# A change to a kernel

A Trainium2 kernel in raw Bass. Each change is traced through the code before it is run; then its result is given, and at the end why.

## The inputs

From the reference program:

~~~python
D_MODEL = 1024
BATCH = 1
SEQ = 1024
DEPTH = 2
CONV_WIDTH = D_MODEL // 2
CONV_HEADS = 8
CONV_K = 3
POOL_WIDTH = D_MODEL // 2
POOL_WINDOWS = (2, 4, 8, 16)
POOL_GROUPS = len(POOL_WINDOWS)
POOL_GROUP_DIM = POOL_WIDTH // POOL_GROUPS
MIX_WIDTH = CONV_WIDTH + POOL_WIDTH
IN_COLS = 4 * CONV_WIDTH + 2 * POOL_WIDTH
NORM_EPS = 1e-6
DEPTH_2 = 1
CHUNK = 64
Q_BLOCK = 128
GMLP_BLOCK = 128
A_GROUPS = 4
A_GDIM = 64
A_WIDTH = A_GROUPS * A_GDIM
B_HEADS = 4
B_QK_DIM = 64
B_V_DIM = 2 * B_QK_DIM
B_WIDTH = B_HEADS * B_V_DIM
C_HEADS = 4
C_HEAD_DIM = 64
C_WIDTH = C_HEADS * C_HEAD_DIM
IDX_HEADS = 8
IDX_DIM = 32
TOPK_MAX = 256
MIX_WIDTH_2 = A_WIDTH + B_WIDTH + C_WIDTH
FFN_HIDDEN = -(-8 * D_MODEL // (3 * 256)) * 256
OFF_A_U = 0
OFF_A_V = OFF_A_U + A_WIDTH
OFF_B_Q = OFF_A_V + A_WIDTH
OFF_B_K = OFF_B_Q + B_HEADS * 2 * B_QK_DIM
OFF_B_V = OFF_B_K + B_HEADS * 2 * B_QK_DIM
OFF_C_Q = OFF_B_V + B_WIDTH
OFF_C_K = OFF_C_Q + C_WIDTH
OFF_C_V = OFF_C_K + C_WIDTH
def setup_inputs(seed=0):
    out = dict(first_inputs(seed))
    for name, value in second_inputs(seed + 1).items():
        if name != "x":
            out[name + "_2"] = value
    return out
def setup_inputs(seed=0):
    import zlib
    import numpy as np
    out = dict(_drawn_inputs(seed))
    spreads = {}
    factors = {'gmlp_b_s_2': 3.404,
     'gmlp_ln_g_2': 7.49,
     'gmlp_ln_b_2': 37.571,
     'lam_q1_2': 4.993,
     'lam_k1_2': 3.666,
     'lam_k2_2': 3.278,
     'diff_subln_g_2': 5.303,
     'ln1_b_2': 2.675,
     'ln2_b_2': 2.84}
    for name, (base, spread) in spreads.items():
        noise = np.random.default_rng([zlib.crc32(name.encode()), seed]).standard_normal(out[name].shape)
        drawn = base * np.exp(spread * noise) if base else spread * noise
        out[name] = jnp.asarray(drawn.astype(out[name].dtype))
    for name, factor in factors.items():
        out[name] = (out[name] * factor).astype(out[name].dtype)
    return out
~~~

## The kernel

This version passes the check below. Parts that the changes do not touch are left out, as marked.

~~~python
import math
from contextlib import ExitStack, contextmanager
import concourse.bass as bass
from concourse import mybir
FP32 = mybir.dt.float32
FP32R = mybir.dt.float32r
INT32 = mybir.dt.int32
BF16 = mybir.dt.bfloat16
ALU = mybir.AluOpType
ACT = mybir.ActivationFunctionType
AX = mybir.AxisListType
P = 128
D = 1024
T = 1024
KT = D // P
TT = T // P
HALF = 512
LAYERS = 2
CW = D // 2
CB = CW // P
# ... lines 21 to 24 left out
P1_ROLES = 6
SPLIT = 4
P1_LOOP = 2 * P1_ROLES
P1_UNITS = P1_ROLES * CB + P1_ROLES
ROLE_AT = [r * CW for r in (0, 2, 1, 3, 4, 5)]
ROLE_ORDER = (0, 1, 2, 4, 3, 5)
HALF_ORDER = ((4, 5, 0, 1, 2, 3), (4, 1, 0, 2, 3, 5))
AG, AD = 4, 64
A_W = AG * AD
BH, BQK, BV = 4, 64, 128
# ... lines 35 to 48 left out
FB = FFN // P
# ... lines 50 to 53 left out
FG = 6
GROUPS = [FB % FG] + [FG] * (FB // FG)
# ... lines 56 to 96 left out
    def did(self, instruction):
        instruction.then_inc(self.sem, 1)
        self.n += 1
        self.eng.wait_ge(self.sem, self.n + self.off)
# ... lines 101 to 107 left out
def loop(eng, count, tally=None, per=0):
    start = tally.n if tally else 0
    with eng.Fori(0, count) as i:
        if tally:
            tally.off = i * per
        yield i
    if tally:
        assert tally.n - start == per, (tally.n - start, per)
        tally.n, tally.off = start + per * count, 0
def build(nc, x, c, w_ada, b_ada, g_pre, w_in, w_conv, w_pool, pool_scale, w_out, g_post,
# ... lines 118 to 125 left out
    x_mid = nc.dram_tensor("x_mid", [P, KT, T], FP32).ap()
    w_ada_v = w_ada.rearrange("l (p t) n -> l p t n", t=KT)
    with ExitStack() as ctx:
        def sb(name, shape, dt=FP32):
            return ctx.enter_context(nc.sbuf_tensor(name, shape, dt))
        def sem(name):
            return ctx.enter_context(nc.semaphore(name))
        with ExitStack() as inner:
            act_hi = inner.enter_context(nc.sbuf_tensor("act_hi", [P, KT, T], FP32R))
            act_lo = inner.enter_context(nc.sbuf_tensor("act_lo", [P, KT, T], FP32R))
        act_region = sb("act_region", [P, 2 * KT, T])
# ... lines 137 to 139 left out
        ones = sb("ones", [P, P])
        params_wpool = sb("params_wpool", [P, 2, P])
        params, wpool_now = params_wpool[:, 0, :], params_wpool[:, 1, :]
        c_nat = params_wpool[:].rearrange("p a d -> p (a d)")
        params2 = sb("params2", [P, P])
        c_col = sb("c_col", [P, KT])
# ... lines 146 to 150 left out
        win_fix = sb("win_fix", [P, CB, 16])
# ... lines 152 to 218 left out
        lam_rows = w_region[:, 5, 0:4 * BQK].rearrange("p (a d) -> p a d", a=4)
        lam = sb("lam", [P, 2])
# ... lines 221 to 241 left out
        late_piece, late_sum = [sq, sq_sum], sq_odd
        ada_sum, shift_sum = conv, u_buf
        x_junk = [u_buf[:], gate_buf[:], gp_buf[:], sq[:], sq_odd[:], win_a[:, PAD:], win_b[:, PAD:], cu[:, TAPS - 1:]]
        bank = [ctx.enter_context(nc.psum_tensor(f"pair{i}", [P, T], FP32)) for i in range(4)]
        scale_cols, shift_cols = bank[0][:, 256:256 + KT], bank[3][:, 0:KT]
        raw_loaded = [sem(f"raw_loaded{s}") for s in range(2)]
        hi_ready, lo_ready, unit_done = sem("hi_ready"), sem("lo_ready"), sem("unit_done")
        par_loaded, small_loaded = sem("par_loaded"), sem("small_loaded")
        x_tile = [sem(f"x_tile{t}") for t in range(TT)]
        scale_loaded = [sem(f"scale_loaded{t}") for t in range(KT)]
        shift_loaded = x_tile
        c_loaded, x_squared, mod_ready = sem("c_loaded"), sem("x_squared"), sem("mod_ready")
        ada_used, ada_col = sem("ada_used"), sem("ada_col")
        const_ready, id_ready = sem("const_ready"), sem("id_ready")
        par_T, par_ready, xT_done, xT_ready = sem("par_T"), sem("par_ready"), sem("xT_done"), sem("xT_ready")
        silu_c, turn_half = sem("silu_c"), sem("turn_half")
        s_hi, s_lo = sem("s_hi"), sem("s_lo")
        t_ready = sem("t_ready")
        u_copied, c_used, b_used, gate_done, p_copied, gp_done = (
# ... lines 261 to 264 left out
        xsq_ready, p_half, gp_half = sem("xsq_ready"), sem("p_half"), sem("gp_half")
        diag_ready, rstd_spread = sem("diag_ready"), sem("rstd_spread")
        diag2_ready, rstd2_spread = sem("diag2_ready"), sem("rstd2_spread")
        late_loaded = [sem(f"late_loaded{n}") for n in range(2)]
        late_used, late_col, late_taken = sem("late_used"), sem("late_col"), sem("late_taken")
        x_even, x_odd, y_scaled = sem("x_even"), sem("x_odd"), sem("y_scaled")
# ... lines 271 to 281 left out
        ROW_PSCALE = ROW_CONV + LAYERS * TAPS * CB
        N_ROWS = ROW_PSCALE + LAYERS * CB
# ... lines 284 to 287 left out
        UL = P1_UNITS + 2 * KT
# ... lines 289 to 291 left out
        U_FFN = U_OUT2 + 2 * KT
        U_GROUP = [U_FFN + sum(2 * n + KT for n in GROUPS[:g]) + (SPLIT if g else 0) for g in range(len(GROUPS))]
        U_LAST = U_GROUP[-1] + 2 * GROUPS[-1]
# ... lines 295 to 297 left out
        N_ROWS2 = ROW2_SUB + 1
# ... lines 299 to 327 left out
        def half(a):
            return slice(a * HALF, (a + 1) * HALF)
# ... lines 330 to 340 left out
        def x_here(t):
            if t < TT // 2:
                return x_tile[t], 16
            return scale_loaded[2 * (t - TT // 2)], 32
# ... lines 345 to 347 left out
            return o_ss[:, t, c_:c_ + 1]
        SUM_1, SUM_2, NEG_MEAN, RSTD = range(4)
# ... lines 350 to 357 stand in the diff
            for t in range(TT // 2):
                sp.dma_start(yT[:, t, :], x[0, t * P:(t + 1) * P, :]).then_inc(x_tile[t], 16)
            for t in range(KT):
                sp.dma_start(act_region[:, t, :], w_ada_v[0, :, t, D:2 * D]).then_inc(scale_loaded[t], 16)
            def load(u, slot, src):
                sp.wait_ge(hi_ready, 1 + u)
                sp.wait_ge(lo_ready, 1 + u)
# ... lines 365 to 369 left out
            for l in range(LAYERS):
                for q in range(P1_LOOP):
                    if l == 0 and q == 1:
                        for t in range(KT):
                            if t < TT // 2:
                                sp.wait_ge(x_tile[t], 16)
                            sp.dma_start(act_region[:, KT + t, :], w_ada_v[0, :, t, 0:D]).then_inc(shift_loaded[t], 16)
# ... lines 377 to 383 stand in the diff
                    load_in(l, l * UL + q, q % 2, 0, HALF_ORDER[q // P1_ROLES][q % P1_ROLES])
                with loop(sp, CB - 1) as j:
                    for q, r in enumerate(ROLE_ORDER):
                        load_in(l, l * UL + P1_LOOP + P1_ROLES * j + q, q % 2, j + 1, r)
                for n in range(2 * KT):
                    load_out(l, n)
                    if l == LAYERS - 1 and n in (KT + 1, KT + 3):
                        s_ = (n - KT - 1) // 2
                        sp.wait_ge(y_conv, 1 + CB * LAYERS)
# ... lines 393 to 402 stand in the diff
              .then_inc(raw_loaded[0], 16)
            load(U_IDX + 1, 1, w_in_2v[:, :, OFF_I_Q:OFF_I_Q + P])
            sp.wait_ge(x_even, KT // 2 * 2 * LAYERS)
            sp.wait_ge(x_odd, KT // 2 * 2 * LAYERS)
            sp.dma_start(x_mid[:, :, half(1)], xT[:, :, half(1)]).then_inc(x_kept, 16)
            load(U_IDX + 2, 0, w_in_2v[:, :, OFF_I_Q + P:OFF_I_K])
            def unit_load(n):
                u = U_PROJ + n
                sp.wait_ge(hi_ready, 1 + u)
                if n < 2:
                    sp.wait_ge(lo_ready, 1 + u)
# ... lines 414 to 482 left out
        def _(pool):
# ... lines 484 to 486 left out
            own.did(g.affine_select(out=identity[:], in_=identity[:], compare_op=ALU.not_equal, fill=1.0,
                                    base=0, pattern=[[-1, P]], channel_multiplier=1))
# ... lines 489 to 589 left out
        def _(act):
# ... lines 591 to 625 left out
            def hi_next(base, j, per, r):
                act.wait_ge(unit_done, 1 + base + per * j + r + 2)
                s_ = (base + r) % 2
                act.wait_ge(raw_loaded[s_], j * (8 * per) + 16 * ((base + r) // 2 + 2))
                A(w_hi[s_][:], w_raw[s_][:], ACT.Copy).then_inc(hi_ready, 1)
# ... lines 631 to 633 left out
            def in_hi(l, a, ks):
                for k in ks:
                    act.wait_ge(t_ready, (2 * l + a) * KT + k + 1)
                    A(act_hi[:, k, half(a)], yT[:, k, half(a)], ACT.Identity, bias=mod[:, l, k:k + 1]).then_inc(s_hi, 1)
            def y_hi(l, a, ks):
                for k in ks:
                    if a == 0:
                        if k == 0:
                            act.wait_ge(turn_half, (CB - 1) * (l + 1))
                            act.wait_ge(y_conv, 1 + CB * l + CB)
                        if k >= CB:
                            act.wait_ge(y_pool, 1 + CB * l + k - CB + 1)
                    A(act_hi[:, k, half(a)], yT[:, k, half(a)], ACT.Copy).then_inc(s_hi, 1)
# ... lines 647 to 664 left out
            def role(l, j, r, split=False):
                n = CB * l + j
                if r == 0:
                    act.wait_ge(c_used, 1 + n)
                    A(u_buf[:], bank[0][:], ACT.Copy).then_inc(u_copied, 1)
                if r == 3:
                    act.wait_ge(y_conv, 1 + n)
                    A(gate_buf[:], bank[3][:], ACT.Silu).then_inc(gate_done, 1)
                if r == 4:
                    act.wait_ge(mixed, 1 + n)
                    A(wpool_now, wpool_sb[:, bass.ds(CB * l + j, 1), :].rearrange("p a d -> p (a d)"),
                      ACT.Copy).then_inc(wpool_ready, 1)
                    act.wait_ge(pooled, 1 + n)
                    if split:
                        A(p_buf[:, PAD + HALF:], bank[0][:, half(1)], ACT.Copy).then_inc(p_copied, 1)
                    else:
                        A(p_buf[:, PAD:], bank[0][:], ACT.Copy).then_inc(p_copied, 1)
                if r == 5:
                    act.wait_ge(y_pool, 1 + n)
                    if split:
                        act.wait_ge(gp_half, 2 * l + 1)
                        A(gp_buf[:, half(0)], gp_buf[:, half(0)], ACT.Silu).then_inc(gp_half, 1)
                        A(gp_buf[:, half(1)], bank[1][:, half(1)], ACT.Silu).then_inc(gp_done, 1)
                    else:
                        A(gp_buf[:], bank[1][:], ACT.Silu).then_inc(gp_done, 1)
            def p_first(l):
                act.wait_ge(unit_done, 2 + l * UL + 1)
                act.wait_ge(pooled, 1 + CB * l)
                A(p_buf[:, PAD:PAD + HALF], bank[0][:, half(1)], ACT.Copy).then_inc(p_half, 1)
            def gp_first(l):
                act.wait_ge(unit_done, 2 + l * UL + 2)
                act.wait_ge(y_pool, 1 + CB * l)
                A(gp_buf[:, half(0)], bank[1][:, half(1)], ACT.Copy).then_inc(gp_half, 1)
            for r in range(2):
                act.wait_ge(raw_loaded[r], 16)
                A(w_hi[r][:], w_raw[r][:], ACT.Copy).then_inc(hi_ready, 1)
            act.wait_ge(mod_ready, 1)
            in_hi(0, 0, range(KT))
            token_squares(range(TT // 2, TT))
            for l in range(LAYERS):
                base, out0 = l * UL, l * UL + P1_UNITS
                for q in range(P1_ROLES):
# ... lines 707 to 713 stand in the diff
                    if q == 1:
                        gp_first(l)
                    if l == 0 and q in (3, 4):
                        in_hi(0, 1, range(4 * (q - 3), 4 * (q - 2)))
                    if l and q == 0:
                        root(3, 1)
                    if l and q in (1, 2):
                        x_squares(1, range(4 * (q - 1), 4 * q))
# ... lines 722 to 740 stand in the diff
                own.did(A(table[:], ones[:, 0:1], ACT.Sqrt))
                for d in range(KT):
                    hi_at(out0 + d + 2)
                    o_taken(l, 0, d)
                    if d < 2:
                        y_hi(l, 1, range(4 * d, 4 * d + 4))
                for d in range(KT):
# ... lines 748 to 754 left out
                        root(2, 0)
                    if l == 0 and d in (4, 5):
# ... lines 757 to 762 stand in the diff
                            .then_inc(vw_hi_done, 1)
            def b_leave(t):
                if t == 0:
                    act.wait_ge(x_kept, 16)
# ... lines 767 to 785 left out
            act.wait_ge(unit_done, 1 + U_IDX + 2 + 2)
            A(proj[:, S_IQ + 1, :], bank[1][:], ACT.Copy).then_inc(iq_copied, 1)
            act.wait_ge(raw_loaded[U_PROJ % 2 ^ 1], 16 * ((U_PROJ + 1) // 2 + 1))
            A(w_hi[(U_PROJ + 1) % 2][:], w_raw[(U_PROJ + 1) % 2][:], ACT.Copy).then_inc(hi_ready, 1)
# ... lines 790 to 1021 left out
        def _(dve):
            v = nc.vector
            own = Tally(dve, dve_own)
            for s_ in (c_used, y_conv, pooled, y_pool, f_mul, late_taken):
                dve.sem_inc(s_, 1)
            dve.sem_inc(lo_ready, 2)
# ... lines 1028 to 1039 left out
            def token_rooted(a, between=None):
                dve.wait_ge(x_squared, (a + 1) * TT // 2)
                r = rstd_col[:, tiles(a)]
                own.did(v.tensor_scalar(r, r, 1.0 / D, RMS_EPS, ALU.mult, ALU.add))
                v.reciprocal(r, r).then_inc(var_ready, 1)
                if between:
                    between()
# ... lines 1047 to 1053 stand in the diff
                own.did(v.tensor_scalar(r, bank[3][:, a * HALF:a * HALF + TT // 2], 1.0 / D, RMS_EPS,
                                        ALU.mult, ALU.add))
# ... lines 1056 to 1088 stand in the diff
                                    ALU.add))
            def pre(l):
                own.did(v.scalar_tensor_tensor(pre_gain[:, l], mod[:, l, KT:2 * KT], 1.0,
                                               params[:, ROW_G_PRE + l * KT:ROW_G_PRE + (l + 1) * KT],
                                               ALU.add, ALU.mult))
            def post(l):
# ... lines 1095 to 1106 stand in the diff
                    .then_inc(lo_ready, 1)
            def lo_next(base, j, per, r):
                dve.wait_ge(hi_ready, 1 + base + per * j + r + 4)
                s_ = (base + r) % 2
                v.tensor_tensor(w_lo[s_][:], w_raw[s_][:], f32(w_hi[s_][:]), ALU.subtract)\
                    .then_inc(lo_ready, 1)
# ... lines 1113 to 1117 left out
            def in_lo(l, a, ks):
                for k in ks:
                    dve.wait_ge(s_hi, (4 * l + a) * KT + k + 1)
                    v.scalar_tensor_tensor(act_lo[:, k, half(a)], yT[:, k, half(a)], mod[:, l, k:k + 1],
                                           f32(act_hi[:, k, half(a)]), ALU.add, ALU.subtract).then_inc(s_lo, 1)
            def y_lo(l, a, ks):
                for k in ks:
                    dve.wait_ge(s_hi, (4 * l + 2 + a) * KT + k + 1)
                    v.tensor_tensor(act_lo[:, k, half(a)], yT[:, k, half(a)], f32(act_hi[:, k, half(a)]), ALU.subtract)\
                        .then_inc(s_lo, 1)
            def y_normed(l, a, ks):
                dve.wait_ge(rstd_spread, 2 + ((1, 3), (5, 6))[l][a])
                dve.wait_ge(o_copied, (2 * l + a + 1) * KT)
                for k in ks:
# ... lines 1132 to 1135 left out
                    else:
                        own.did(i)
                        v.tensor_tensor(xT[:, k, half(a)], xT[:, k, half(a)], yT[:, k, half(a)], ALU.add)\
                            .then_inc(x_even, 1)
            def x_lo(a, ks):
                for k in ks:
# ... lines 1142 to 1148 stand in the diff
                if r == 1:
                    dve.wait_ge(u_copied, n + 1)
                    v.tensor_tensor(cu[:, TAPS - 1:], bank[1][:], u_buf[:], ALU.mult).then_inc(c_used, 1)
                    dve.wait_ge(c_used, 1 + n + 1)
                    tap = ROW_CONV + l * TAPS * CB
# ... lines 1154 to 1179 left out
                if r == 5:
                    dve.wait_ge(gp_done, 1 + n + 1)
                    dve.wait_ge(mixed, 1 + n + 1)
                    v.scalar_tensor_tensor(yT[:, bass.ds(CB + j, 1), :].rearrange("p a t -> p (a t)"), bank[2][:],
                                           col(ROW_PSCALE + l * CB), gp_buf[:], ALU.mult, ALU.mult)\
                        .then_inc(y_pool, 1)
                    if l == 0:
                        dve.wait_ge(late_col, j + 2)
# ... lines 1188 to 1197 stand in the diff
            v.tensor_tensor(mod_all[:, 0:KT], shift_cols, params[:, ROW_B_ADA:ROW_B_ADA + KT], ALU.add)\
             .then_inc(mod_ready, 1)
            dve.wait_ge(mod_ready, 1)
            in_lo(0, 0, range(KT))
            for l in range(LAYERS):
                base, out0 = l * UL, l * UL + P1_UNITS
                if l == 0:
                    for q in range(P1_ROLES):
                        if q == 0:
                            turned_x(range(4, 6))
                        lo_at(base + q + 2)
                        if q == 0:
                            token_rooted(1, lambda: turned_x(range(6, TT)))
                        if q == 1:
                            in_scale(0, 1, range(4))
                        if q == 2:
# ... lines 1214 to 1219 stand in the diff
                    y_normed(0, 1, range(2))
                    lo_at(base + 3)
                    y_normed(0, 1, range(2, 6))
                    lo_at(base + 4)
                    y_normed(0, 1, range(6, KT))
                    lo_at(base + 5)
                    rooted(4, 1)
                    in_scale(1, 1, range(2))
# ... lines 1228 to 1251 stand in the diff
                        y_lo(l, 1, range(4 * d, 4 * d + 4))
                for d in range(KT):
                    lo_at(out0 + KT + d + 2)
# ... lines 1255 to 1298 left out
            for n, (i, a, w, hh) in enumerate(ROUNDS):
                sc = score[:, sel_at(i) + a:sel_at(i) + a + w]
                for g in range(4):
# ... lines 1302 to 1304 left out
                    if h == 0:
                        x_ = v.tensor_scalar(sc, r, index_w[:, i, h:h + 1], None, ALU.mult)
                    else:
                        x_ = v.scalar_tensor_tensor(sc, r, index_w[:, i, h:h + 1], sc, ALU.mult, ALU.add)
# ... lines 1309 to 1687 left out
        def _(pe):
            mm = nc.tensor.matmul
            pe.sem_inc(mixed, 1)
# ... lines 1691 to 1704 left out
            tr(bank[0][:, HALF:HALF + N_ROWS2], params2_raw[0:N_ROWS2, :],
               identity[0:N_ROWS2, 0:N_ROWS2]).then_inc(par_T, 1)
            def columns(src, out):
                for k in range(KT):
                    i = mm(out[:, k:k + 1], src[:, k * P:(k + 1) * P], ones[:, 0:1], start=True, stop=True)
                return i
            def token_cols(src, o, a, first, last):
                for t in range(TT // 2):
                    i_ = mm(o[:, a * HALF + t:a * HALF + t + 1], src[:, a * HALF + t * P:a * HALF + (t + 1) * P],
                            ones[:, 0:1], start=first and t == 0, stop=last and t == TT // 2 - 1)
                return i_
            def spread(a, n):
                pe.wait_ge(diag_ready, n)
# ... lines 1718 to 1737 stand in the diff
                pe.wait_ge(hi_ready, 1 + u + 2)
                pe.wait_ge(lo_ready, 1 + u + 2)
                for k in range(kt):
                    if split is not None:
                        pe.wait_ge(sems[0], split + k + 1)
                        pe.wait_ge(sems[1], split + k + 1)
                    for w, a in ((w_hi, hi), (w_hi, lo), (w_lo, hi)):
# ... lines 1745 to 1748 left out
                i.then_inc(unit_done, 1)
            def half_product(u, b, a, wait_split=None, order=range(KT), hi=act_hi, lo=act_lo, between=None, tokens=None):
                pe.wait_ge(hi_ready, 1 + u + 2)
                pe.wait_ge(lo_ready, 1 + u + 2)
                o = bank[b][:, half(a)]
                tokens = half(a if tokens is None else tokens)
                for k in order:
                    if wait_split:
                        wait_split(k)
                    if between and k == KT // 2:
                        between()
                    for w, x_ in ((w_hi, hi), (w_hi, lo), (w_lo, hi)):
# ... lines 1761 to 1766 stand in the diff
            def by_halves(u, slot, pair):
                pe.wait_ge(hi_ready, 1 + u + 2)
                pe.wait_ge(lo_ready, 1 + u + 2)
                for h in range(2):
                    for k in range(KT):
                        for w, a in ((w_hi, act_hi), (w_hi, act_lo), (w_lo, act_hi)):
                            i = mm(bank[pair][:, half(h)], w[slot][:, k, :], a[:, k, half(h)],
                                   start=(k == 0 and w is w_hi and a is act_hi), stop=(k == KT - 1 and w is w_lo))
                    i.then_inc(unit_done if h else turn_half, 1)
            def mixing(l, j):
# ... lines 1777 to 1784 left out
                if l == 0:
                    pe.wait_ge(late_used, (j + 1) * KT)
                    pe.wait_ge(gate_done, 1 + n + 1)
                    columns(late_sum, bank[3]).then_inc(late_col, 1)
            def input_turn(l, j):
# ... lines 1790 to 1792 left out
                pe.wait_ge(gp_done, 1 + n)
# ... lines 1794 to 1819 left out
            for l in range(LAYERS):
                base, out0 = l * UL, l * UL + P1_UNITS
                for q, r in enumerate(HALF_ORDER[0]):
# ... lines 1823 to 1837 left out
                    half_product(base + q, r % SPLIT, r // SPLIT, (lambda k: split_at(4 * l * KT, k)) if q == 0 else None,
                                 between=chain_step, tokens=0)
# ... lines 1840 to 1843 left out
                    if l and q == 2:
                        x_stat(1, 0)
# ... lines 1846 to 1851 stand in the diff
                        pe.wait_ge(gp_half, 2 * l + 1)
                    if r == 0:
                        pe.wait_ge(p_copied, 1 + CB * l + 1)
                    if r == 5:
                        pe.wait_ge(c_used, 1 + CB * l + 1)
                    half_product(base + P1_ROLES + q, r % SPLIT, 1,
                                 (lambda k: split_at((4 * l + 1) * KT, k)) if q == 0 else None)
                mixing(l, 0)
# ... lines 1860 to 1867 stand in the diff
                pe.wait_ge(y_pool, 1 + CB * l + CB)
                pe.wait_ge(gate_done, 1 + CB * l + CB)
                if l == 0:
                    pe.wait_ge(late_taken, 1 + CB)
# ... lines 1872 to 1887 left out
            def v_chunk(n, between=(), middle=None):
# ... lines 1889 to 1894 left out
                for k in range(KT):
# ... lines 1896 to 1902 left out
                    for c_, (x_, w) in enumerate(((act_hi, vw_hi), (act_lo, vw_hi), (act_hi, vw_lo))):
                        i_ = mm(o, x_[:, k, t * P:(t + 1) * P], w[:, k, :], start=(k == 0 and c_ == 0),
# ... lines 1905 to 1910 left out
            def index_round(n):
                i, a, w, hh = ROUNDS[n]
                if n == 0:
                    pe.wait_ge(iq_copied, 2)
                    pe.wait_ge(ik_copied, 5)
                    for t in range(TT):
                        i_ = tr(bank[3][:, t * 64:(t + 1) * 64], index_tmp[:, t * P:(t + 1) * P], identity[0:64, 0:64])
# ... lines 1918 to 1925 left out
            def unit(n, pair, between=()):
# ... lines 1927 to 1929 left out
                for k in range(KT):
                    for w, a in ((w_hi, act_hi), (w_hi, act_lo), (w_lo, act_hi)):
                        for h in range(2):
                            i_ = mm(bank[pair][:, h * HALF:(h + 1) * HALF], w[u % 2][:, k, :],
# ... lines 1934 to 1960 left out
            for g in range(AG):
                i_ = tr(bank[2][:, g * P:(g + 1) * P], ws_raw[:, g, :], identity[:])
# ... lines 1963 to 2001 left out
            def turn(item, k):
# ... lines 2003 to 2009 left out
                for t in range(i + 1):
                    i_ = tr(bank[2][:, t * P:(t + 1) * P], prob[item % 3][k][:, t * P:(t + 1) * P], identity[:])
                i_.then_inc(pT_done, 1)
            def values(item, k):
# ... lines 2014 to 2020 left out
                for t in range(i + 1):
# ... lines 2022 to 2026 left out
                    i_ = mm(o, probT[g % 2][:, t * P:(t + 1) * P], w, start=(t == 0), stop=(t == i))
                i_.then_inc(pv_done, 1)
            def c_turn(i):
# ... lines 2030 to 2032 left out
                for b in range(2):
                    i_ = tr(cT_bank[:, b, :], c_nat[:, b * P:(b + 1) * P], identity[:])
# ... lines 2035 to 2055 left out
            def o_turn(a):
                pe.wait_ge(ob_normed, a + 1)
                for h in range(BH):
# ... lines 2059 to 2062 left out
                    for n in range(TT // 2):
                        i_ = tr(bank[2 + h % 2][:, half(h // 2)][:, n * P:(n + 1) * P],
# ... lines 2065 to 2070 left out
            def x1_split(a, k):
                pe.wait_ge(s_hi, SP_X1 + a * KT + k + 1)
                pe.wait_ge(s_lo, SP_X1 + a * KT + k + 1)
# ... lines 2074 to 2078 left out
            def ln_variance(a):
                pe.wait_ge(sq2_added, (a + 1) * (KT - 1))
                for t in range(TT // 2):
                    i_ = mm(bank[3][:, a * HALF + t:a * HALF + t + 1], sum2[:, a * HALF + t * P:a * HALF + (t + 1) * P],
                            ones[:, 0:1], start=t == 0, stop=t == TT // 2 - 1)
                i_.then_inc(var_mm, 1)
            def ln_spread(a):
                pe.wait_ge(diag2_ready, a + 1)
                mm(bank[2][:, half(a)], ones[:], rstd2_diag[:, half(a)], start=True, stop=True).then_inc(rstd2_spread, 1)
# ... lines 2088 to 2106 left out
            for q in range(SPLIT):
# ... lines 2108 to 2111 left out
                half_product(U_FFN + q, q, 0, (lambda k: x1_split(0, k)) if q == 0 else None,
                             between=(lambda: ln_spread(1)) if q == 3 else None)
                if q == 0:
# ... lines 2115 to 2122 stand in the diff
                    ug, first = ug + SPLIT, SPLIT // 2
                with loop(pe, n - first) as j:
# ... lines 2125 to 2128 left out
                if g < len(GROUPS) - 1:
                    with loop(pe, KT // 2) as j:
                        for r in range(2):
                            pe.wait_ge(acc_added, 1 + g * KT + 2 * j + r)
# ... lines 2133 to 2135 left out
            def f_split(k):
                pe.wait_ge(f_hi_done, F_AT[-1] + k + 1)
                pe.wait_ge(f_lo_done, F_AT[-1] + k + 1)
            def turn_rows(o, t, ks):
                for k in ks:
                    i_ = tr(o[:, k * P:(k + 1) * P], z[:, k, t * P:(t + 1) * P], identity[:])
                return i_
            A_DONE = 2 + len(GROUPS) * KT
            def out_turn(t):
                pe.wait_ge(acc_added, A_DONE)
                if t >= 2:
                    pe.wait_ge(out_copied, t - 1)
                turn_rows(bank[t % 2], t, range(KT)).then_inc(outT_done, 1)
# ... lines 2149 to 2156 stand in the diff
                    if a and d == 5:
                        pe.wait_ge(acc_added, A_DONE + KT // 2)
                        for i in range(TT // 2):
# ... lines 2160 to 2162 left out
            pe.wait_ge(acc_added, A_DONE + KT - 1)
            for i in range(3):
                turn_rows(bank[i], TT // 2 + i, range(KT // 2, KT - 1))
            pe.wait_ge(acc_added, A_DONE + KT)
# ... lines 2167 to 2185 left out
~~~

## The check

Each version is built for the chip and then run in the instruction-level simulator with its race detector on. The run must end, and the outputs must be finite and agree with the reference within bounds. A version can fail by a data race, a semaphore race, a deadlock, NaN or inf, wrong values, a read of memory that it has not written, or a refusal by the build. The simulator fills memory that was never written with NaN and refuses most reads of bytes that still belong to an earlier tile.

## Change 1, to the kernel above

~~~diff
--- before.py
+++ after.py
@@ -350,8 +350,8 @@
         g_row, b_row = sq2, sum2
         ON_POOL = (0, 1, 2, 4)
         ADA_EARLY = 2
-        SHIFT_ON_PE = 6
-        LATE_ROLE = (0, 0, 1, 1, 2, 2, 3, 3)
+        SCALE_ON_PE, SHIFT_ON_PE = 6, 5
+        FIRST_LATE = {1: (2, 3), 3: (4, 5), 4: (6, 7)}
         block = ctx.enter_context(nc.Block())
         @block.sync
         def _(sp):
@@ -377,7 +377,10 @@
                     if l == 0 and q == 2:
                         for t in range(TT // 2, TT):
                             i = 2 * (t - TT // 2)
-                            sp.wait_ge(ada_used, i + 2)
+                            if i < SCALE_ON_PE:
+                                sp.wait_ge(ada_used, i + 2)
+                            else:
+                                sp.wait_ge(ada_col, 1)
                             sp.dma_start(x_tile_rows(t), x[0, t * P:(t + 1) * P, :].rearrange("p (a c) -> p a c", a=2))\
                               .then_inc(scale_loaded[i], 16)
                         sp.dma_start(wpool_sb[:], w_pool.rearrange("l g c d -> c (l g) d")).then_inc(small_loaded, 16)
@@ -393,10 +396,6 @@
                         sp.wait_ge(y_pool, 1 + CB * LAYERS)
                         sp.dma_start(vw_raw[:, 4 * s_:4 * s_ + 4, :],
                                      w_in_2v[:, 4 * s_:4 * s_ + 4, OFF_B_V:OFF_B_V + HALF]).then_inc(vw_loaded[s_], 16)
-                    if l == LAYERS - 1 and n == KT + 5:
-                        sp.wait_ge(x_even, KT // 2 * (2 * l + 1))
-                        sp.wait_ge(x_odd, KT // 2 * (2 * l + 1))
-                        sp.dma_start(x_mid[:, :, half(0)], xT[:, :, half(0)]).then_inc(x_kept, 16)
             sp.wait_ge(hi_ready, 1 + U_IDX)
             sp.wait_ge(lo_ready, 1 + U_IDX)
             sp.dma_start(w_raw[0][:, :, 0:IN_W - OFF_I_K], w_in_2v[:, :, OFF_I_K:IN_W])\
@@ -707,7 +706,7 @@
                     hi_at(base + q + 2)
                     if l == 0 and q == 0:
                         root(0, 1)
-                        act.wait_ge(par_ready, 1)
+                        act.wait_ge(par_ready, 2)
                         A(lam[:], lam[:], ACT.Exp).then_inc(lam_exp, 1)
                     if q == 0:
                         p_first(l)
@@ -722,19 +721,24 @@
                     if l and q == 3:
                         root(4, 1)
                     if l and q == 4:
-                        in_hi(1, 1, range(5))
+                        in_hi(1, 1, range(3))
                     if l and q == 5:
-                        in_hi(1, 1, range(5, KT))
+                        in_hi(1, 1, range(3, KT))
                 if l == 0:
                     act.wait_ge(small_loaded, 16)
                 for q, r in enumerate(HALF_ORDER[1]):
                     hi_at(base + P1_ROLES + q + 2)
                     role(l, 0, r, split=True)
-                with loop(act, CB - 1) as j:
+                with loop(act, CB - 2) as j:
                     for q, r in enumerate(ROLE_ORDER):
                         hi_next(base + P1_LOOP, j, P1_ROLES, q)
                         role(l, j + 1, r)
-                y_hi(l, 0, range(KT))
+                for q, r in enumerate(ROLE_ORDER):
+                    if q == P1_ROLES - 1:
+                        y_hi(l, 0, range(KT - 1))
+                    hi_next(base + P1_LOOP, CB - 2, P1_ROLES, q)
+                    role(l, CB - 1, r)
+                y_hi(l, 0, range(KT - 1, KT))
                 if l == 0:
                     act.wait_ge(late_used, 4 * KT)
                     act.wait_ge(late_col, 1 + CB)
@@ -757,6 +761,8 @@
                         in_hi(1, 0, range(4 * (d - 4), 4 * (d - 3)))
                     if l and d in (1, 2):
                         x_hi(0, range(4 * (d - 1), 4 * d))
+                    if l and d == 2:
+                        act.dma_start(x_mid[:, :, half(0)], xT[:, :, half(0)]).then_inc(x_kept, 16)
                     if l and d in (5, 6):
                         act.wait_ge(vw_loaded[d - 5], 16)
                         A(vw_hi[:, 4 * (d - 5):4 * (d - 4), :], vw_raw[:, 4 * (d - 5):4 * (d - 4), :], ACT.Copy)\
@@ -1047,7 +1053,6 @@
                 dve.wait_ge(rstd_ready, a + 1)
                 dve.wait_ge(const_ready, 1)
                 diagonal(a)
-            token_rooted(0)
             def rooted(chain, a):
                 dve.wait_ge(stat_done, chain)
                 r = rstd_col[:, tiles(a)]
@@ -1056,33 +1061,39 @@
                 v.reciprocal(r, r).then_inc(var_ready, 1)
                 dve.wait_ge(rstd_ready, chain + 2)
                 diagonal(a)
-            dve.wait_ge(par_T, 1)
-            own.did(v.tensor_copy(params[:, 0:N_ROWS], bank[0][:, 0:N_ROWS]))
-            own.did(v.tensor_copy(params2[:, 0:N_ROWS2], bank[0][:, HALF:HALF + N_ROWS2]))
-            dve.wait_ge(lam_loaded, 16 * 4)
-            for m in range(2):
-                own.did(v.tensor_tensor(lam_rows[:, 2 * m, :], lam_rows[:, 2 * m, :], lam_rows[:, 2 * m + 1, :],
-                                        ALU.mult))
-                own.did(v.tensor_reduce(lam[:, m:m + 1], lam_rows[:, 2 * m, :], AX.X, ALU.add))
-            dve.sem_inc(par_ready, 1)
-            dve.wait_ge(silu_c, 1)
-            own.did(v.reciprocal(win_fix[:], win_fix[:]))
+            def lambda_sums():
+                dve.wait_ge(lam_loaded, 16 * 4)
+                for m in range(2):
+                    own.did(v.tensor_tensor(lam_rows[:, 2 * m, :], lam_rows[:, 2 * m, :], lam_rows[:, 2 * m + 1, :],
+                                            ALU.mult))
+                    own.did(v.tensor_reduce(lam[:, m:m + 1], lam_rows[:, 2 * m, :], AX.X, ALU.add))
+                dve.sem_inc(par_ready, 1)
             def ada_add(acc, piece, t, used):
                 if t == 0:
                     i = v.tensor_scalar(acc[:], piece, c_col[:, t:t + 1], None, ALU.mult)
                 else:
                     i = v.scalar_tensor_tensor(acc[:], piece, c_col[:, t:t + 1], acc[:], ALU.mult, ALU.add)
                 i.then_inc(used, 1)
-            for t in range(KT):
-                dve.wait_ge(scale_loaded[t], 16)
-                ada_add(ada_sum, act_region[:, t, :], t, ada_used)
-                dve.wait_ge(ada_used, t + 1)
+            def scale_add(ts):
+                for t in ts:
+                    dve.wait_ge(scale_loaded[t], 16)
+                    ada_add(ada_sum, act_region[:, t, :], t, ada_used)
+                    dve.wait_ge(ada_used, t + 1)
+            dve.wait_ge(silu_c, 1)
+            scale_add(range(2))
+            token_rooted(0, lambda: scale_add(range(2, 3)))
+            scale_add(range(3, SCALE_ON_PE))
+            dve.wait_ge(par_T, 1)
+            own.did(v.tensor_copy(params[:, 0:N_ROWS], bank[0][:, 0:N_ROWS]))
+            own.did(v.tensor_copy(params2[:, 0:N_ROWS2], bank[0][:, HALF:HALF + N_ROWS2]))
+            dve.sem_inc(par_ready, 1)
+            lambda_sums()
+            own.did(v.reciprocal(win_fix[:], win_fix[:]))
             def shift_add(ts):
                 for t in ts:
                     dve.wait_ge(shift_loaded[t], shift_there(t))
                     ada_add(shift_sum, act_region[:, KT + t, :], t, ada_used)
-                    dve.wait_ge(ada_used, KT + t + 1)
-            shift_add(range(2))
+                    dve.wait_ge(ada_used, SCALE_ON_PE + t + 1)
             mod_all = mod[:].rearrange("p l n -> p (l n)")
             dve.wait_ge(ada_col, 1)
             own.did(v.tensor_tensor(mod_all[:, KT:2 * KT], scale_cols, params[:, ROW_B_ADA + KT:ROW_B_ADA + 2 * KT],
@@ -1095,12 +1106,11 @@
                 own.did(v.tensor_tensor(post_gain[:, l], mod[:, l, 2 * KT:3 * KT],
                                         params[:, ROW_G_POST + l * KT:ROW_G_POST + (l + 1) * KT], ALU.mult))
             pre(0)
-            def late_pieces(j, r):
-                for t in range(KT):
-                    if LATE_ROLE[t] == r:
-                        dve.wait_ge(late_loaded[t % 2], j * (8 * KT) + 16 * (t // 2 + 1))
-                        ada_add(late_sum, late_piece[t % 2][:], t, late_used)
-                        dve.wait_ge(late_used, j * KT + t + 1)
+            def late_pieces(j, ts):
+                for t in ts:
+                    dve.wait_ge(late_loaded[t % 2], j * (8 * KT) + 16 * (t // 2 + 1))
+                    ada_add(late_sum, late_piece[t % 2][:], t, late_used)
+                    dve.wait_ge(late_used, j * KT + t + 1)
             def lo_at(u):
                 dve.wait_ge(hi_ready, 1 + u + 2)
                 v.tensor_tensor(w_lo[u % 2][:], w_raw[u % 2][:], f32(w_hi[u % 2][:]), ALU.subtract)\
@@ -1142,7 +1152,7 @@
                     dve.wait_ge(s_hi, SP_X + a * KT + k + 1)
                     v.tensor_tensor(act_lo[:, k, half(a)], xT[:, k, half(a)], f32(act_hi[:, k, half(a)]), ALU.subtract)\
                         .then_inc(s_lo, 1)
-            def role(l, j, q, r):
+            def role(l, j, r):
                 n = CB * l + j
                 def col(row):
                     return params[:, bass.ds(row + j, 1)]
@@ -1188,10 +1198,8 @@
                         v.tensor_tensor(mod_all[:, bass.ds((ADA_EARLY + j) * KT, KT)], bank[3][:, 0:KT],
                                         params[:, bass.ds(ROW_B_ADA + (ADA_EARLY + j) * KT, KT)], ALU.add)\
                             .then_inc(late_taken, 1)
-                if l == 0 and q < 4:
-                    late_pieces(j, q)
             in_scale(0, 0, range(KT))
-            shift_add(range(2, SHIFT_ON_PE))
+            shift_add(range(SHIFT_ON_PE))
             for r in range(2):
                 lo_at(r)
             dve.wait_ge(ada_col, 2)
@@ -1214,6 +1222,8 @@
                             in_scale(0, 1, range(4, KT))
                         if q in (3, 4):
                             in_lo(0, 1, range(4 * (q - 3), 4 * (q - 2)))
+                        if q == 5:
+                            late_pieces(0, range(2))
                 else:
                     lo_at(base + 2)
                     rooted(3, 1)
@@ -1228,24 +1238,36 @@
                     for k in range(2, KT):
                         in_lo(1, 1, range(k - 2, k - 1))
                         in_scale(1, 1, range(k, k + 1))
-                        if k == 3:
+                        if k == 2:
                             lo_at(base + 6)
+                        if k == 5:
+                            lo_at(base + 7)
                     in_lo(1, 1, range(KT - 2, KT))
-                    lo_at(base + 7)
                 dve.wait_ge(s_lo, (4 * l + 2) * KT)
                 for q, r in enumerate((4, None, 1, 2, 3, 5)):
                     lo_at(base + P1_ROLES + q + 2)
-                    role(l, 0, q, r)
-                with loop(dve, CB - 1, own, 8) as j:
+                    role(l, 0, r)
+                    if l == 0 and q in FIRST_LATE:
+                        late_pieces(0, FIRST_LATE[q])
+                with loop(dve, CB - 2, own, 8) as j:
                     for q, r in enumerate(ROLE_ORDER):
                         lo_next(base + P1_LOOP, j, P1_ROLES, q)
-                        role(l, j + 1, q, r)
+                        role(l, j + 1, r)
+                        if l == 0 and q < KT // 2:
+                            late_pieces(j + 1, range(2 * q, 2 * q + 2))
+                for q, r in enumerate(ROLE_ORDER):
+                    if q == P1_ROLES - 1:
+                        y_lo(l, 0, range(KT - 1))
+                    lo_next(base + P1_LOOP, CB - 2, P1_ROLES, q)
+                    role(l, CB - 1, r)
+                    if l == 0 and q < KT // 2:
+                        late_pieces(CB - 1, range(2 * q, 2 * q + 2))
+                y_lo(l, 0, range(KT - 1, KT))
                 if l == 0:
                     dve.wait_ge(late_taken, 1 + CB)
                     post(0)
                     pre(1)
                     post(1)
-                y_lo(l, 0, range(KT))
                 for d in range(KT):
                     lo_at(out0 + d + 2)
                     if d < 2:
@@ -1718,20 +1740,39 @@
                 mm(bank[2][:, half(a)], ones[:], rstd_diag[:, half(a)], start=True, stop=True).then_inc(rstd_spread, 1)
             pe.wait_ge(const_ready, 1)
             pe.wait_ge(xT_ready, TT // 2)
+            for _ in range(4):
+                mm(bank[1][:, half(0)], ones[:], xT[:, 0, half(0)], start=True, stop=True)
             spread(0, 1)
-            pe.wait_ge(ada_used, KT)
+            def keep_warm(n):
+                for _ in range(n):
+                    mm(bank[1][:, half(0)], ones[:], xT[:, 0, half(0)], start=True, stop=True)
+            keep_warm(1)
             pe.wait_ge(par_ready, 1)
-            columns(ada_sum, scale_cols).then_inc(ada_col, 1)
+            pe.wait_ge(silu_c, 1)
+            for t in range(SCALE_ON_PE, KT):
+                pe.wait_ge(scale_loaded[t], 16)
+                for k in range(KT):
+                    mm(scale_cols[:, k:k + 1], act_region[:, t, k * P:(k + 1) * P], c_col[:, t:t + 1],
+                       start=t == SCALE_ON_PE and k == 0, stop=False)
+                if t < KT - 1:
+                    keep_warm(1)
+            pe.wait_ge(ada_used, SCALE_ON_PE)
+            for k in range(KT):
+                i = mm(scale_cols[:, k:k + 1], ada_sum[:, k * P:(k + 1) * P], ones[:, 0:1], start=False, stop=k == KT - 1)
+            i.then_inc(ada_col, 1)
+            keep_warm(5)
             for t in range(SHIFT_ON_PE, KT):
                 pe.wait_ge(shift_loaded[t], shift_there(t))
                 for k in range(KT):
                     mm(shift_cols[:, k:k + 1], act_region[:, KT + t, k * P:(k + 1) * P], c_col[:, t:t + 1],
                        start=t == SHIFT_ON_PE and k == 0, stop=False)
-            pe.wait_ge(ada_used, KT + SHIFT_ON_PE)
+                keep_warm(1)
+            pe.wait_ge(ada_used, SCALE_ON_PE + SHIFT_ON_PE)
             for k in range(KT):
                 i = mm(shift_cols[:, k:k + 1], shift_sum[:, k * P:(k + 1) * P], ones[:, 0:1], start=False,
                        stop=k == KT - 1)
             i.then_inc(ada_col, 1)
+            keep_warm(1)
             pe.sem_inc(unit_done, 2)
             pe.sem_inc(late_col, 1)
             def product(u, slot, pair, split=None, kt=KT, hi=act_hi, lo=act_lo, sems=(s_hi, s_lo)):
@@ -1761,6 +1802,28 @@
                         i_ = mm(o, w[u % 2][:, k, :], x_[:, k, tokens], start=(k == order[0] and w is w_hi and x_ is hi),
                                 stop=(k == order[-1] and w is w_lo))
                 i_.then_inc(unit_done, 1)
+            def half_pair(u, banks, a, wait_split, kt=KT, hi=act_hi, lo=act_lo, tokens=None, second=None):
+                pe.wait_ge(hi_ready, 1 + u + 2)
+                pe.wait_ge(lo_ready, 1 + u + 2)
+                tokens = half(a if tokens is None else tokens)
+                def row(n, k):
+                    for w, x_ in ((w_hi, hi), (w_hi, lo), (w_lo, hi)):
+                        i_ = mm(bank[banks[n]][:, half(a)], w[(u + n) % 2][:, k, :], x_[:, k, tokens],
+                                start=(k == 0 and w is w_hi and x_ is hi), stop=(k == kt - 1 and w is w_lo))
+                    if k == kt - 1:
+                        i_.then_inc(unit_done, 1)
+                for k in range(kt):
+                    wait_split(k)
+                    row(0, k)
+                    if k == 2:
+                        pe.wait_ge(hi_ready, 1 + u + 3)
+                        pe.wait_ge(lo_ready, 1 + u + 3)
+                        if second:
+                            second()
+                    if 2 < k < kt - 1:
+                        row(1, k - 3)
+                for k in range(kt - 4, kt):
+                    row(1, k)
             def split_at(n, k):
                 pe.wait_ge(s_hi, n + k + 1)
                 pe.wait_ge(s_lo, n + k + 1)
@@ -1846,6 +1909,13 @@
                     if l and q == 3:
                         x_stat(1, 4)
                 for q, r in enumerate(HALF_ORDER[1]):
+                    if l and q < 2:
+                        if q == 0:
+                            pe.wait_ge(p_half, l + 1)
+                            half_pair(base + P1_ROLES, (r % SPLIT, HALF_ORDER[1][1] % SPLIT), 1,
+                                      lambda k: split_at((4 * l + 1) * KT, k),
+                                      second=lambda: pe.wait_ge(gp_half, 2 * l + 1))
+                        continue
                     if r == 4:
                         pe.wait_ge(p_half, l + 1)
                     if r == 1:
@@ -1860,8 +1930,9 @@
                 with loop(pe, CB - 1) as j:
                     input_turn(l, j + 1)
                 pe.wait_ge(p_copied, 1 + CB * l + CB)
-                pe.wait_ge(gp_done, 1 + CB * l + CB)
                 for d in range(KT):
+                    if d == 1:
+                        pe.wait_ge(gp_done, 1 + CB * l + CB)
                     if d >= 2:
                         pe.wait_ge(o_copied, 2 * l * KT + d - 1)
                     half_product(out0 + d, d % 2, 0, (lambda k: split_at((4 * l + 2) * KT, k)) if d == 0 else None)
@@ -2115,8 +2186,9 @@
                     ln_mean(1)
                 if q == 2:
                     ln_variance(1)
-            for q in range(SPLIT):
-                half_product(U_FFN + SPLIT + q, q, 1, (lambda k: x1_split(1, k)) if q == 0 else None)
+            half_pair(U_FFN + SPLIT, (0, 1), 1, lambda k: x1_split(1, k))
+            for q in range(2, SPLIT):
+                half_product(U_FFN + SPLIT + q, q, 1)
             for g, n in enumerate(GROUPS):
                 ug, first = U_GROUP[g], 0
                 if g == 0:
@@ -2149,8 +2221,11 @@
             for a in range(2):
                 for d in range(KT):
                     pe.wait_ge(acc_added, 2 + (len(GROUPS) - 1 + a) * KT + d - 1)
-                    half_product(U_LAST + a * KT + d, 2 + d % 2, a, f_split if a + d == 0 else None, range(GROUPS[-1]),
-                                 f_hi, f_lo)
+                    if a + d == 0:
+                        half_pair(U_LAST, (2, 3), 0, f_split, GROUPS[-1], f_hi, f_lo,
+                                  second=lambda: pe.wait_ge(acc_added, 2 + (len(GROUPS) - 1) * KT))
+                    if a or d >= 2:
+                        half_product(U_LAST + a * KT + d, 2 + d % 2, a, None, range(GROUPS[-1]), f_hi, f_lo)
                     if a and d in (0, 2):
                         out_turn(d)
                         out_turn(d + 1)
~~~

### Trace

1. Hunks in order.
 - Constants: `SCALE_ON_PE, SHIFT_ON_PE = 6, 5`; `FIRST_LATE` replaces `LATE_ROLE`.
 - SP: the reload of `act_region` slots 6 and 7 waits on `ada_col`; the `x_mid` half 0 DMA leaves SP.
 - ACT: `par_ready` 2; `in_hi(1,1)` splits 3/5; the last conv trip is peeled with `y_hi` inside; the `x_mid` half 0 DMA is issued here on `x_kept`.
 - DVE: prologue reordered, `ada_used` recounted, late pieces moved, `lo_at` moved, last trip peeled.
 - PE: warm matmuls into `bank[1]`; two scale pieces accumulated in `scale_cols`; `half_pair` in three places; the `gp_done` wait moves to d=1.

2. Modulation counts. `scale_add` covers 0..5 and `shift_add` 0..4, so `ada_used` ends at 6+5=11. PE waits for `SCALE_ON_PE` (6) and for 11. DVE waits t+1 and 6+t+1. SP waits 2, 4 and 6 for i=0, 2, 4, and `ada_col` 1 for i=6. Slots 6 and 7 are read by PE before the matmul that increments `ada_col`, so the reload is ordered. The second increment of `scale_loaded[6]` comes after PE's wait for 16. Counts close.

3. Does the new scale accumulation collide with the parameter rows? `scale_cols` is columns 256..263 of `bank[0]`, the bank holding the N_ROWS columns. PE waits `par_ready` 1, which DVE raises after both `own.did` copies. Lambda raises it to 2, and ACT's `lam` read waits for 2. The group starts once with `start=t == SCALE_ON_PE and k == 0`; the later columns find clear bits and overwrite, as the Trainium skill's PSUM page describes. `keep_warm` starts its groups in another bank and cannot clear those bits.

4. Prologue deadlock? DVE now waits `silu_c` and pieces 0 and 1 before `token_rooted(0)`. PE's `spread(0,1)` precedes its own wait for `par_ready`, and DVE supplies the diagonal before the parameters. ACT's order between the silu and its first root is left out, so no cycle is shown. The readers of `bank[1]` before the first four warm matmuls are also left out; `xT_ready` 4 covers the copied x tiles. `xT[:, 0, half(0)]` is covered by the same wait.

5. Early late pieces. `late_sum` is `sq_odd`, which is `x_junk[4]`, written by ACT for token tile 4. `late_pieces(0, range(2))` at q=5 follows `token_rooted(1)`, which waited `x_squared` 8. Remaining pieces of j=0 are 2..7 from `FIRST_LATE`; j=1,2 are in the loop and j=3 in the peeled trip, each 8. Next j starts after role 5 waited `late_col` j+2. The loader's lines are left out.

6. Peeled trip. At q=5 ACT runs `y_hi` for k 0..6 before `hi_next`. It waits `turn_half` 3(l+1), meaning the last role-5 unit has finished token half 0. That unit's weights came from `hi_next` at q=3, two units ahead, so no cycle arises. `y_conv` 1+4l+4 comes from q=4; k=6 needs `y_pool` 1+4l+3, given by the trip before. k=7 is done after role 5. DVE follows through `s_hi`. The sum of `s_hi` steps stays 8. The loops on other engines keep CB-1 trips, matching 2+1.

7. `half_pair`, kt=8: row 1 runs k 0..3 in the loop at k=3..6, then `range(4, 8)`. For kt=6 it runs 0 and 1 at k=3,4, then 2..5. Each row has one start and one stop, and unit 0 finishes before unit 1, so `unit_done` order holds. Layer 1: PE at k=2 needs the weights of base+7. ACT converts them at q=5 before `in_hi` 3..7, after unit base+5 is done. DVE splits them at k=5, after `in_lo` of k=3; neither needs PE progress. `gp_half` 3 comes from `gp_first`. Final group: `second` waits 2+3*8, what d=1 needed. FFN uses `bank[1]` half 1, whose old content precedes layer norm.

8. Moved `gp_done`: out unit d=0 writes `bank[0]`, guarded by `p_copied`; d=1 writes `bank[1]`, the bank ACT's role 5 reads, guarded. Closed.

9. The `x_mid` DMA. Before, SP issued both copies: half 0 after `x_even` and `x_odd` 12, half 1 after 16. Both increment `x_kept` by 16. Now ACT issues half 0 at d=2 after `x_hi(0, 4..7)`, while SP still issues `dma_start(x_mid[:, :, half(1)], ...).then_inc(x_kept, 16)`. ACT's `b_leave` waits `x_kept` 16. Which DMA meets that 16? Data readiness of half 0 rests on the waits inside `x_hi`, which are left out, though its reads cover all eight k.

10. Following the semaphore: SP waits on `hi_ready`, `lo_ready`, `x_even` and `x_odd` before half 1. None is shown to come from completion of ACT's DMA. If ACT's 16 can still be pending then, SP's increments can contribute to the count. The Trainium skill's DMA page warns that two in-flight DMAs sharing one semaphore can pass a wait before the first has landed, and that completion is not ordered through the shared engines. Formerly both came from one queue; now two queues raise one semaphore. Only a printed chain from the wait of 16 to SP's second DMA would close it, and no such chain appears; the calls of `b_leave` are left out.

11. Weighing. Arithmetic, banks and weight slots close in the visible lines. The prologue order and late loader remain hidden but plausible. The strongest visible exposure is the `x_kept` wait of 16 with increments from ACT's and SP's queues. The forecast is a semaphore race, held with moderate confidence because the ordering around `b_leave` is unseen.

Verdict before the run: it fails with a semaphore race (chance of passing: 44 in 100).

### Result

The version passed the check. It also gave the right result on a Trainium2 chip.

## Why change 1 passed

A near version deadlocked:

~~~text
DeadlockException: Deadlock detected!
simulate(): machine quiescent with 7 timeline(s) still parked — deadlock:
  Core 0: PE waits for DVE, DVE waits for PE.
  The program has branches, so an instruction said to be still to come may never run.
  Core 0: PE is stuck at I-7212 (EventSemaphore, just before kernel.py:1731): late_used (Sem162) is 7 and must be >= 8. DVE I-3645 (TensorScalarPtr, kernel.py:1075) would add 1, but comes 1 instruction after I-3643, where DVE is stuck; 16 more instructions would add to it.
[cut]
~~~

From that version to this one:

~~~diff
--- before.py
+++ after.py
@@ -352,5 +352,5 @@
         ADA_EARLY = 2
         SCALE_ON_PE, SHIFT_ON_PE = 6, 5
-        FIRST_LATE = {1: (2, 3), 3: (4,), 4: (5, 6), 5: (7,)}
+        FIRST_LATE = {1: (2, 3), 3: (4, 5), 4: (6, 7)}
         block = ctx.enter_context(nc.Block())
         @block.sync
~~~

The tightest place is the cycle between DVE and PE over the late pieces of j=0. In `mixing(0, 0)`, PE does `pe.wait_ge(late_used, (j + 1) * KT)`, a wait for 8, and only then raises `late_col` from its preset 1 to 2. DVE's `role(0, 0, 5)`, at q=5 of the printed order, does `dve.wait_ge(late_col, j + 2)`, a wait for 2. All eight pieces must therefore come before role 5 on DVE's queue.

`FIRST_LATE = {1: (2, 3), 3: (4, 5), 4: (6, 7)}` ensures this: two pieces from `late_pieces(0, range(2))`, then 4, 6 and 8 after q=1, 3 and 4. In the loop and the peeled trip, `q < KT // 2` places all eight at q=0..3, also before q=5.

The near version had `4: (5, 6), 5: (7,)`. Since `late_pieces` follows `role`, piece 7 stood behind the `late_col` wait. Its message shows `late_used` at 7 with 8 needed, and the missing add just after the point where DVE is stuck. The message does not name that DVE wait; it is likely the `late_col` one. The "16 more instructions" fit eight in the loop body and eight in the peeled trip. The deciding rule, that no engine may wait for a signal depending on its own later instruction, follows from the code and is confirmed by the message.

The trace in hindsight. Step 5 missed the decisive place. It counted the pieces and cited `late_col` j+2, but never set `pe.wait_ge(late_used, (j + 1) * KT)` beside `dve.wait_ge(late_col, j + 2)`. Listing DVE's order for j=0 would have shown eight pieces before role 5, and how little room there was.

Steps 9 to 11 made the wrong forecast. Step 10 treated SP's single queue as the former protection of `x_kept`. The Trainium skill's DMA page says completion is not FIFO per issuing engine, so one queue never protected it. Both copies raised `x_kept` before the change too, and the move to ACT alone creates no new sharing. The step took an order that was not printed as missing. Which order separates the 16 from the half 1 increment is not shown; the run reported no race there, so the passing version does not show the named fault in the simulator. The counts in steps 2, 6 and 7 stand on recount.

To carry over. When accumulation pieces are redistributed among roles, list the consumer's full-count wait and the producer engine's own wait on that consumer's result, and check that every piece precedes the latter in queue order.
